# A change to a kernel

A Trainium2 kernel in Tile for eight cores. Each change is traced through the code before it is run; then its result is given, and at the end why.

## The inputs

From the reference program:

~~~python
D_MODEL = 1024
BATCH = 1
SEQ = 1024
DEPTH = 1
EPS = 1e-6
NEG_INF = -1e30
Q_BLOCK = 128
MLA_HEADS = 8
MLA_NOPE = 64
MLA_ROPE = 32
MLA_V = 64
MLA_Q_RANK = 384
MLA_KV_RANK = 256
ROPE_THETA = 10000.0
NSA_HEADS = 8
NSA_KV_HEADS = 2
NSA_REP = NSA_HEADS // NSA_KV_HEADS
NSA_DH = 64
L_CMP = 32
D_CMP = 16
CMP_HID = 128
L_SEL = 64
N_SEL = 16
W_WIN = 512
D_MIX = MLA_HEADS * MLA_V + NSA_HEADS * NSA_DH
NSA_KV = NSA_KV_HEADS * NSA_DH
D_IN = MLA_Q_RANK + MLA_KV_RANK + MLA_ROPE + NSA_HEADS * NSA_DH + 6 * NSA_KV + 3 * NSA_HEADS
D_FF = 2816
CONV_W = 3
kernel_name = 'mla_nsa_hybrid_convffn'
_drawn_inputs = setup_float32
def setup_float32(seed: int = 0) -> dict:
    key = jax.random.key(0)
    ks = jax.random.split(key, 20)
    f32 = jnp.float32
    L = DEPTH
    def nrm(k, shape, fan_in):
        return jax.random.normal(k, shape, f32) * (fan_in ** -0.5)
    def gain(k, shape):
        return 1.0 + 0.01 * jax.random.normal(k, shape, f32)
    return {
        'x': jax.random.normal(ks[0], (BATCH, SEQ, D_MODEL), f32),
        'attn_norm': gain(ks[1], (L, D_MODEL)),
        'w_in': nrm(ks[2], (L, D_MODEL, D_IN), D_MODEL),
        'q_norm': gain(ks[3], (L, MLA_Q_RANK)),
        'kv_norm': gain(ks[4], (L, MLA_KV_RANK)),
        'w_uq': nrm(ks[5], (L, MLA_Q_RANK, MLA_HEADS * (MLA_NOPE + MLA_ROPE)), MLA_Q_RANK),
        'w_ukv': nrm(ks[6], (L, MLA_KV_RANK, MLA_HEADS * (MLA_NOPE + MLA_V)), MLA_KV_RANK),
        'cmp_pos_k': 0.1 * jax.random.normal(ks[7], (L, L_CMP, NSA_DH), f32),
        'cmp_pos_v': 0.1 * jax.random.normal(ks[8], (L, L_CMP, NSA_DH), f32),
        'cmp_k_w1': nrm(ks[9], (L, L_CMP, NSA_DH, CMP_HID), L_CMP * NSA_DH),
        'cmp_k_w2': nrm(ks[10], (L, CMP_HID, NSA_DH), CMP_HID),
        'cmp_v_w1': nrm(ks[11], (L, L_CMP, NSA_DH, CMP_HID), L_CMP * NSA_DH),
        'cmp_v_w2': nrm(ks[12], (L, CMP_HID, NSA_DH), CMP_HID),
        'w_o': nrm(ks[13], (L, D_MIX, D_MODEL), D_MIX),
        'ffn_norm': gain(ks[14], (L, D_MODEL)),
        'w_up': nrm(ks[15], (L, D_MODEL, 2 * D_FF), D_MODEL),
        'conv_w': nrm(ks[16], (L, CONV_W, 2 * D_FF), CONV_W),
        'conv_b': 0.01 * jax.random.normal(ks[17], (L, 2 * D_FF), f32),
        'w_down': nrm(ks[18], (L, D_FF, D_MODEL), D_FF),
        'final_norm': gain(ks[19], (D_MODEL,)),
    }
def setup_float32(seed=0):
    import zlib
    import numpy as np
    out = dict(_drawn_inputs(seed))
    spreads = {}
    factors = {'attn_norm': 8.0,
     'q_norm': 8.0,
     'kv_norm': 8.0,
     'cmp_pos_k': 8.0,
     'ffn_norm': 32.247,
     'conv_b': 32.195,
     'final_norm': 32.258,
     'cmp_pos_v': 8.0}
    for name, (base, spread) in spreads.items():
        noise = np.random.default_rng([zlib.crc32(name.encode()), seed]).standard_normal(out[name].shape)
        drawn = base * np.exp(spread * noise) if base else spread * noise
        out[name] = jnp.asarray(drawn.astype(out[name].dtype))
    for name, factor in factors.items():
        out[name] = (out[name] * factor).astype(out[name].dtype)
    return out
def setup_inputs():
    return {k: jnp.asarray(v).astype(jnp.bfloat16) for k, v in setup_float32(0).items()}
~~~

## The kernel

This version passes the check below. Parts that the changes do not touch are left out, as marked.

~~~python
from contextlib import ExitStack
import numpy as np
import ml_dtypes
import concourse.bass as bass
from concourse import mybir
from concourse.libnrt import get_dma_mask_from_physical, logical_to_physical_core_id
BF = mybir.dt.bfloat16
F32 = mybir.dt.float32
F16 = mybir.dt.float16
AX = mybir.AxisListType
OP = mybir.AluOpType
AF = mybir.ActivationFunctionType
bf16 = ml_dtypes.bfloat16
MS = 256.0
S = 1024
D = 1024
NT = 8
DIN = 1976
H = 8
NCMP = 63
EPS = 1e-6
NEG = -1e30
NFF = 22
NA = 14
G8 = [list(range(8))]
C_CQ, C_CKV, C_KR, C_QN = 0, 384, 640, 672
C_KC, C_VC, C_KS, C_VS, C_KW, C_VW, C_GT = 1184, 1312, 1440, 1568, 1696, 1824, 1952
def input_shard_spec():
    return {}
def _tables():
    t = {}
    i = np.arange(128)
    ident = np.eye(128, dtype=np.float32)
# ... lines 34 to 46 left out
    cc = np.tile(np.concatenate([c, c], 0), (4, 1))
    ss = np.tile(np.concatenate([-s, s], 0), (4, 1))
# ... lines 49 to 64 left out
    t["kaug"] = ka.astype(np.float16)
    kw = ka.copy()
    kw[0] = 0.0
    t["kaugw"] = kw.astype(np.float16)
# ... lines 69 to 72 left out
    t["caug"] = ca.astype(np.float16)
    t["id16"] = ident.astype(np.float16)
    sel = np.zeros((8, 2, 2), np.float32)
    sel[1:] = np.eye(2)
    t["selh"] = sel.astype(bf16)
    return t
def kernel(tc, ins, outs):
    nc = tc.nc
    ET = mybir.EngineType
    with tc.manual_schedule(engines={ET.PE, ET.Activation, ET.DVE, ET.SP}):
        _body(tc, nc, ins, outs)
def _body(tc, nc, ins, outs):
    tb = {k: nc.inline_tensor(v, name="tb_" + k) for k, v in _tables().items()}
    x = ins["x"][0]
    out = outs[0][0]
    w_in = ins["w_in"][0].rearrange("(k p) c -> p k c", p=128)
    w_uq = ins["w_uq"][0].rearrange("(k p) c -> p k c", p=128)
    w_ukv = ins["w_ukv"][0].rearrange("(k p) c -> p k c", p=128)
# ... lines 91 to 93 left out
    V, SC, GP = nc.vector, nc.scalar, nc.gpsimd
    sd, ad = nc.sync.dma_start, nc.scalar.dma_start
    def mm(o, l, r, start, stop):
        nc.tensor.matmul(o, l, r, start=start, stop=stop, skip_group_check=True)
    def act(o, i, f, **kw):
        SC.activation(o, i, f, **kw)
    def after(d, r):
        tc.add_manual_dep(
            d.ins, r.ins.name,
            mybir.DependencyInfo(mybir.DependencyClass.Sync, mybir.DependencyReason.DATA),
            reason="load paced by compute",
        )
        return d
    def row(a):
        return ins[a][0].rearrange("(a b) -> a b", b=128)
    with ExitStack() as es:
        P = es.enter_context(tc.tile_pool(name="P", bufs=1))
        gA = P.tile([128, 112], F32, name="gA")
        epst, mhalf, onef = gA[:, 109:110], gA[:, 110:111], gA[:, 111:112]
        V.memset(epst, EPS)
        V.memset(mhalf, -0.5)
        V.memset(onef, 1.0)
        SC.preload_act_table_set("natural_log_exp_and_others")
        cst = P.tile([128, 128 * 5 + 504 + 8], BF, name="cst")
        ident, ones, mask1, maskw, nident = (cst[:, 128 * a : 128 * a + 128] for a in range(5))
        cmask = cst[:, 640:1144]
        valid = cst[:, 1144:1152]
        id16 = P.tile([128, 128], F16, name="id16")
        x_sb = P.tile([128, D], BF, name="x_sb")
        xh = P.tile([2, D], BF, name="xh")
        selh = P.tile([2, 2], BF, name="selh")
        gB = P.tile([128, 88], F32, name="gB")
        gfin = P.tile([128, D], BF, name="gfin")
        WO = P.tile([128, 8, D], BF, name="WO")
        WUa = P.tile([128, 8, 2, NA * 128], BF, name="WUa")
        R3 = P.tile([128, 8, 130], BF, name="R3")
        S3 = P.tile([128, 8, 130], BF, name="S3")
        xT = P.tile([128, 8, 130], BF, name="xT")
        As = ExitStack()
        A = As.enter_context(tc.tile_pool(name="A", bufs=1, side="right"))
        R1 = A.tile([128, 8, 322], F16, name="R1")
        R2a = A.tile([128, 8, 384], F16, name="R2a")
        R2b = A.tile([128, 8, 392], BF, name="R2b")
        praw = A.tile([16, 2, 128], BF, name="praw")
        W1 = A.tile([128, 2, 16, 128], BF, name="W1")
        w2k = A.tile([128, 64], BF, name="w2k")
        w2v = A.tile([128, 64], BF, name="w2v")
        posT = A.tile([128, 2, 16], BF, name="posT")
        kcmp = A.tile([128, 64], F16, name="kcmp")
        vcmp = A.tile([64, 66], BF, name="vcmp")
        O = A.tile([128, 8, 128], BF, name="O")
        hb = A.tile([128, 2], F32, name="hb")
        graw1 = A.tile([128, 128], BF, name="graw1")
        graw2 = A.tile([128, 128], BF, name="graw2")
        AW = As.enter_context(tc.tile_pool(name="AW", bufs=2, side="right"))
        P1s = ExitStack()
        P1 = P1s.enter_context(tc.tile_pool(name="P1", bufs=1))
        WI = P1.tile([128, 8, DIN], BF, name="WI")
        WQ = P1.tile([128, 3, 768], BF, name="WQ")
        WQN = P1.tile([128, 3, 8, 64], BF, name="WQN")
        WQR = P1.tile([128, 3, 8, 32], BF, name="WQR")
        WKN = P1.tile([128, 2, 8, 64], BF, name="WKN")
        WQS = P1.tile([128, 3, 8, 32], BF, name="WQS")
        WKRS = P1.tile([128, 8, 32], BF, name="WKRS")
        WKV = P1.tile([128, 2, 1024], BF, name="WKV")
        S1 = P1.tile([128, 8, 322], F16, name="S1")
        S2a = P1.tile([64, 8, 384], F16, name="S2a")
        S2b = P1.tile([128, 8, 392], BF, name="S2b")
        rope = P1.tile([128, 256], F32, name="rope")
        gfr = S3[0:1, :, 2:130]
        xn = P1.tile([128, D], F16, name="xn")
        nT = P1.tile([128, 8, 128], F16, name="nT")
        wz = P1.tile([128, 512], BF, name="wz")
        Cs = ExitStack()
        cc = Cs.enter_context(tc.collective(replica_groups=G8, shared_outs=[R1[:], R2a[0:64], R2b[:], R3[:]], sems=4))
        V.memset(wz[:], 0.0)
        sd(out=WI[:, 0:1, 0:672], in_=w_in[:, 0:1, 0:672])
        pid = nc.sync.partition_id()
        sd(out=x_sb[:], in_=x[bass.ds(pid * 128, 128), :])
        ad(out=graw1[0:8], in_=row("attn_norm"))
        ad(out=id16[:], in_=tb["id16"][:, :])
        for k0, k1 in ((1, 3), (3, 5), (5, 8)):
            sd(out=WI[:, k0:k1, 0:672], in_=w_in[:, k0:k1, 0:672])
        sd(out=cst[:, 0:256], in_=tb["cst"][:, 0:256])
        sd(out=graw1[8:11], in_=row("q_norm"))
        sd(out=graw1[11:13], in_=row("kv_norm"))
        sd(out=rope[:], in_=tb["rope"][bass.ds(pid, 1), :, :].rearrange("a p c -> (a p) c"))
        sd(out=WQ[:], in_=w_uq)
        for k in range(0, 8, 4):
            sd(out=WI[:, k : k + 4, 672:1184], in_=w_in[:, k : k + 4, 672:1184])
        sd(out=WKV[:], in_=w_ukv)
        sd(out=graw1[13:21], in_=row("ffn_norm"))
        sd(out=graw1[21:65], in_=row("conv_b"))
        cw = ins["conv_w"][0].rearrange("w (a b) -> w a b", b=128)
        sd(out=graw1[65:109], in_=cw[2])
        sd(out=graw2[0:44], in_=cw[0])
        sd(out=gfr, in_=ins["final_norm"][:].rearrange("(o a b) -> o a b", o=1, b=128))
        sd(out=graw2[44:88], in_=cw[1])
        for k in range(0, 8, 2):
            sd(out=WI[:, k : k + 2, 1184:], in_=w_in[:, k : k + 2, 1184:])
        GP.memset(R2a[64:128, :, :], 0.0)
        GP.memset(R2a[96:128, :, 256:384], MS)
        GP.memset(kcmp[64:128], 0.0)
        sd(out=praw[:, 0, :], in_=ins["cmp_pos_k"][0].rearrange("(a b) d -> a (b d)", b=2))
        sd(out=praw[:, 1, :], in_=ins["cmp_pos_v"][0].rearrange("(a b) d -> a (b d)", b=2))
        sd(out=cst[:, 256:], in_=tb["cst"][:, 256:])
        sd(out=R2a[64:69, :, 0:128], in_=tb["qaug"][bass.ds(pid, 1), :, :].rearrange("a r (s f) -> (a r) s f", f=128))
        sd(out=R2a[64:69, :, 128:256], in_=tb["kaug"][:, :].rearrange("r (s f) -> r s f", f=128))
        sd(out=R2a[64:69, :, 256:384], in_=tb["kaugw"][:, :].rearrange("r (s f) -> r s f", f=128))
        sd(out=kcmp[64:69, :], in_=tb["caug"][:, :])
        PAs = ExitStack()
        PX = PAs.enter_context(tc.psum_pool(name="PX", bufs=2))
        PY = PAs.enter_context(tc.psum_pool(name="PY", bufs=3))
        PZ = PAs.enter_context(tc.psum_pool(name="PZ", bufs=1))
        def warm(n):
            pw = PZ.tile([128, 512], F32, name="pw", tag="acc")
            for _ in range(n):
                mm(pw[:], wz[:, 0:128], wz[:], True, True)
        warm(8)
        junk = S1[:].rearrange("p a b -> p (a b)")[:, 0:D]
        ssx = P1.tile([128, 1], F32, name="ssx")
        ssy = P1.tile([128, 1], F32, name="ssy")
        rsx = P1.tile([128, 1], F32, name="rsx")
        pg0 = PY.tile([128, 8], F32, name="pg0", tag="st")
        mm(pg0[:], graw1[0:8, :], id16[0:8, 0:8], True, True)
        V.tensor_copy(gA[:, 0:8], pg0[:])
        XS = 640
        V.scalar_tensor_tensor(junk[:, XS:], x_sb[:, XS:], 1.0 / D, x_sb[:, XS:], OP.mult, OP.mult, accum_out=ssy[:])
        V.tensor_scalar(ssy[:], ssy[:], EPS, None, OP.add)
        act(junk[:, 0:XS], x_sb[:, 0:XS], AF.Square, accum_out=ssx[:])
        act(rsx[:], ssx[:], AF.Ln, scale=1.0 / D, bias=ssy[:])
        act(rsx[:], rsx[:], AF.Exp, scale=-0.5)
        warm(4)
        for a in range(2):
            V.tensor_scalar(xn[:, a * 512 : a * 512 + 512], x_sb[:, a * 512 : a * 512 + 512], rsx[:], None, OP.mult)
        kr3 = WI[:, :, 640:672].rearrange("p k (a b) -> p k a b", a=2)
        ws3 = WKRS[:].rearrange("p k (a b) -> p k a b", a=2)
        pta = PY.tile([128, 3, 128], F16, name="pta", tag="st")
        ptb = PY.tile([128, 5, 128], F16, name="ptb", tag="st")
        for k in range(8):
            nc.tensor.transpose(pta[:, k, :] if k < 3 else ptb[:, k - 3, :], xn[:, k * 128 : k * 128 + 128], id16[:])
        for k in range(3):
            act(nT[:, k, :], pta[:, k, :], AF.Copy, scale=gA[:, k : k + 1])
        V.tensor_tensor(nT[:, 3:8, :], ptb[:], gA[:, 3:8].unsqueeze(2).to_broadcast([128, 5, 128]), OP.mult)
        GP.tensor_copy(ws3[:, :, 0, :], kr3[:, :, 1, :])
        GP.tensor_copy(ws3[:, :, 1, :], kr3[:, :, 0, :])
        GP.memset(S1[96:128, :, 0:128], 0.0)
        GP.memset(S1[96:128, :, 128:256], MS)
        GP.memset(S1[:, :, 320:322], 1.0)
        z1 = PX.tile([128, 8, 128], F32, name="z1", tag="ps")
        for c in range(5):
            for k in range(8):
                mm(z1[:, c, :], WI[:, k, c * 128 : c * 128 + 128], nT[:, k, :], k == 0, k == 7)
        for k in range(8):
            mm(z1[0:32, 5, :], WI[:, k, 640:672], nT[:, k, :], k == 0, k == 7)
        for k in range(8):
            mm(z1[0:32, 6, :], WKRS[:, k, :], nT[:, k, :], k == 0, k == 7)
        qr4 = WQ[:].rearrange("p k (h c) -> p k h c", h=8)
        kv4 = WKV[:].rearrange("p k (h c) -> p k h c", h=8)
        for k in range(3):
            V.tensor_copy(WQN[:, k, :, :], qr4[:, k, :, 0:64])
            GP.tensor_copy(WQR[:, k, :, :], qr4[:, k, :, 64:96])
            GP.tensor_copy(WQS[:, k, :, 0:16], qr4[:, k, :, 80:96])
            GP.tensor_copy(WQS[:, k, :, 16:32], qr4[:, k, :, 64:80])
        pg = PY.tile([128, 512], BF, name="pg", tag="st")
        nc.tensor.transpose(pg[:, 0:13], graw1[0:13, :], ident[0:13, 0:13])
        sq = S2b[:, 0:5, 0:128]
        act(sq[:, 0:3, :], z1[:, 0:3, :], AF.Square, scale=384.0 ** -0.5)
        act(sq[:, 3:5, :], z1[:, 3:5, :], AF.Square, scale=256.0 ** -0.5)
        nq = PY.tile([128, 4, 128], F32, name="nq", tag="st")
        def nq_mm(k0, k1):
            for t in range(4):
                for k in range(k0, k1):
                    mm(nq[:, t, :], WI[:, k, C_QN + t * 128 : C_QN + t * 128 + 128], nT[:, k, :], k == 0 and t == 0, k == 7)
        nq_mm(0, 4)
        pr = PZ.tile([128, 2, 128], F32, name="pr", tag="acc")
        for c in range(3):
            mm(pr[:, 0, :], ones, sq[:, c, :], c == 0, c == 2)
        for c in range(2):
            mm(pr[:, 1, :], ones, sq[:, 3 + c, :], c == 0, c == 1)
        nq_mm(4, 8)
        rq = P1.tile([128, 2, 128], F32, name="rq")
        act(rq[:], pr[:], AF.Ln, bias=epst)
        act(rq[:], rq[:], AF.Exp, scale=-0.5)
        S2q = S2a[:, :, 0:128].rearrange("p (t e) f -> p t e f", e=2)
        for e in range(2):
            SC.copy(S2q[:, :, e, :], nq[64 * e : 64 * e + 64])
        t1 = P1.tile([128, 2, 128], F32, name="t1")
        cosb, sinb = rope[:, 0:128], rope[:, 128:256]
        krb = P1.tile([32, 1, 128], F16, name="krb")
        V.tensor_tensor(t1[0:32, 0, :], z1[0:32, 5, :], cosb[0:32], OP.mult)
        V.tensor_tensor(t1[0:32, 1, :], z1[0:32, 6, :], sinb[0:32], OP.mult)
        V.tensor_tensor(krb[:, 0, :], t1[0:32, 0, :], t1[0:32, 1, :], OP.add)
        V.tensor_copy(gA[:, 16:21], pg[:, 8:13])
        GP.tensor_copy(S1[64:96, :, 128:256], krb[:].to_broadcast([32, 8, 128]))
        for k in range(2):
            SC.copy(WKN[:, k, :, :], kv4[:, k, :, 0:64])
        cn = P1.tile([128, 5, 128], F16, name="cn")
        for c in range(5):
            V.scalar_tensor_tensor(cn[:, c, :], z1[:, c, :], gA[:, 16 + c : 17 + c], rq[:, c // 3, :], OP.mult, OP.mult)
        pqr = PX.tile([128, 8, 128], F32, name="pqr", tag="ps")
        for t in range(2):
            for k in range(3):
                mm(pqr[:, t, :], WQR[:, k, 4 * t : 4 * t + 4, :].rearrange("p a b -> p (a b)"), cn[:, k, :], k == 0, k == 2)
            for k in range(3):
                mm(pqr[:, 2 + t, :], WQS[:, k, 4 * t : 4 * t + 4, :].rearrange("p a b -> p (a b)"), cn[:, k, :], k == 0, k == 2)
        pq = PZ.tile([128, 4, 128], F32, name="pq", tag="acc")
        for t in range(4):
            for k in range(3):
                mm(pq[:, t, :], WQN[:, k, 2 * t : 2 * t + 2, :].rearrange("p a b -> p (a b)"), cn[:, k, :], k == 0, k == 2)
        pk = [PY.tile([128, 2, 128], F32, name="pk%d" % a, tag="st") for a in range(2)]
        for t in range(4):
            for k in range(2):
                mm(pk[t // 2][:, t % 2, :], WKN[:, k, 2 * t : 2 * t + 2, :].rearrange("p a b -> p (a b)"), cn[:, 3 + k, :], k == 0, k == 1)
        pv = PY.tile([128, 8, 64], F32, name="pv", tag="st")
        for k in range(2):
            mm(pv[:], cn[:, 3 + k, :], kv4[:, k, :, 64:128], k == 0, k == 1)
        t2 = P1.tile([128, 4, 128], F32, name="t2")
        V.tensor_tensor(t2[:, 0:2, :], pqr[:, 0:2, :], cosb.unsqueeze(1).to_broadcast([128, 2, 128]), OP.mult)
        V.tensor_tensor(t2[:, 2:4, :], pqr[:, 2:4, :], sinb.unsqueeze(1).to_broadcast([128, 2, 128]), OP.mult)
        S1r = S1[64:96, :, 0:128].rearrange("p (t e) f -> p t e f", e=4)
        S1q = S1[0:64, :, 0:128].rearrange("p (t e) f -> p t e f", e=2)
        S1k = S1[0:64, :, 128:256].rearrange("p (t e) f -> p t e f", e=2)
        for j in range(4):
            eng = GP if j < 2 else V
            eng.tensor_tensor(S1r[:, :, j, :], t2[32 * j : 32 * j + 32, 0:2, :], t2[32 * j : 32 * j + 32, 2:4, :], OP.add)
        for e in range(2):
            SC.copy(S1q[:, :, e, :], pq[64 * e : 64 * e + 64])
        for e in range(2):
            V.tensor_copy(S1k[:, 0:2, e, :], pk[0][64 * e : 64 * e + 64])
            SC.copy(S1k[:, 2:4, e, :], pk[1][64 * e : 64 * e + 64])
        SC.copy(S1[:, :, 256:320], pv[:])
        inc = cc.remote_dma_broadcast_einops(R1[:], S1[:], remote_sem=cc.sems[0], rearrange="R p S f -> S p R f")
        sd(out=w2k[:], in_=ins["cmp_k_w2"][0])
        sd(out=w2v[:], in_=ins["cmp_v_w2"][0])
        s0 = (pid * 128 + 1022) % 1024
        sd(out=xh[:], in_=x[bass.ds(s0, 2), :])
        sd(out=selh[:], in_=tb["selh"][bass.ds(pid, 1), :, :].rearrange("a p c -> (a p) c"))
# ... lines 332 to 336 left out
        nk = PX.tile([128, 2, 128], F32, name="nk", tag="ps")
        nc_ = PX.tile([128, 2, 128], F32, name="nc_", tag="ps")
        nv = PZ.tile([128, 512], F32, name="nv", tag="acc")
        for k0 in range(0, 8, 2):
            for t, i, c in ((nk, 0, C_KS), (nk, 1, C_KW), (nc_, 0, C_KC), (nc_, 1, C_VC)):
                for k in (k0, k0 + 1):
                    mm(t[:, i, :], WI[:, k, c : c + 128], nT[:, k, :], k == 0 and i == 0, k == 7)
            for k in (k0, k0 + 1):
                mm(nv[:, 0:128], nT[:, k, :], WI[:, k, C_VS : C_VS + 128], k == 0, k == 7)
                mm(nv[:, 128:280], nT[:, k, :], WI[:, k, C_VW : C_VW + 152], False, k == 7)
        for g in range(2):
            r = slice(64 * g, 64 * g + 64)
            V.tensor_copy(S2a[:, 4 * g, 128:384].rearrange("p (a b) -> p a b", a=2), nk[r, :, :])
        for g in range(2):
            V.tensor_copy(
                S2a[:, 4 * g + 1 : 4 * g + 4, 128:384], S2a[:, 4 * g : 4 * g + 1, 128:384].to_broadcast([64, 3, 256])
            )
        cc.remote_dma_broadcast_einops(R2a[0:64], S2a[:], remote_sem=cc.sems[1], rearrange="R p S f -> S p R f")
        cc.wait_inc(cc.sems[0], inc, acquire=[R1[:]])
        for g in range(2):
            r = slice(64 * g, 64 * g + 64)
            SC.copy(S2b[0:64, 4 * g, 0:256].rearrange("p (a b) -> p a b", a=2), nc_[r, :, :])
            SC.copy(S2b[64:128, 4 * g, 0:256].rearrange("p (a b) -> p a b", a=2)[:, :, 0:127], nc_[r, :, 1:128])
            GP.tensor_copy(
                S2b[:, 4 * g + 1 : 4 * g + 4, 0:256], S2b[:, 4 * g : 4 * g + 1, 0:256].to_broadcast([128, 3, 256])
            )
        for g in range(2):
            V.tensor_copy(
                S2b[:, 4 * g, 256:386].rearrange("p (b c) -> p b c", c=65)[:, :, 0:64],
                nv[:, 0:256].rearrange("p (b g c) -> p b g c", b=2, g=2)[:, :, g, :],
            )
        for g in range(2):
            V.tensor_copy(
                S2b[:, 4 * g + 1 : 4 * g + 4, 256:386], S2b[:, 4 * g : 4 * g + 1, 256:386].to_broadcast([128, 3, 130])
            )
        s2done = V.tensor_copy(S2b[:, :, 386:389], nv[:, 256:280].rearrange("p (h c) -> p h c", c=3))
# ... lines 373 to 375 left out
        after(sd(out=W1[:, 0], in_=ins["cmp_k_w1"][0].rearrange("(a b) d e -> (b d) a e", b=2)), s2done)
        after(sd(out=W1[:, 1], in_=ins["cmp_v_w1"][0].rearrange("(a b) d e -> (b d) a e", b=2)), s2done)
        after(sd(out=WO[0:64], in_=w_o[0:512, :].rearrange("(h p) c -> p h c", p=64)), s2done)
        sd(out=WO[64:128], in_=w_o[512:1024, :].rearrange("(h p) c -> p h c", p=64))
        P1s.close()
        PD = es.enter_context(tc.tile_pool(name="PD", bufs=1, reuse_waits="tile"))
        WD = PD.tile([128, NFF, D], BF, name="WD")
        WUb = PD.tile([128, 8, 2, (NFF - NA) * 128], BF, name="WUb")
        def up_piece(c, b, gate=None):
            t, base = (WUa, 0) if c < NA else (WUb, NA)
            o = b * 2816 + c * 128
            dst = t[:, :, b, (c - base) * 128 : (c - base + 2) * 128]
            d = sd(out=dst, in_=w_up[:, :, o : o + 256])
            if gate is not None:
                after(d, gate)
        def dn_piece(c, n):
            sd(out=WD[:, c : c + n, :], in_=w_dn[:, c : c + n, :])
        pieces = []
        for c in range(0, NA, 2):
            pieces += [lambda g, c=c: up_piece(c, 0, g), lambda g, c=c: up_piece(c, 1, g)]
        gat = A.tile([128, 8, 3], F32, name="gat")
        osum = A.tile([128, 8, 64], F32, name="osum")
        class Br:
            pass
        def mk(tag, q, k, v, mrow, scale, win, norm):
            b = Br()
            b.q, b.k, b.v, b.mrow, b.scale, b.win, b.norm = q, k, v, mrow, scale, win, norm
            b.tag = tag
            b.nm = A.tile([128, 8], BF, name="nm" + tag)
            return b
        def p1_step(b, qt):
            lo = max(0, qt - 4) if b.win else 0
            ps = PX.tile([128, 1024], F32, name="ps", tag="ps")
            for c0 in range(lo, qt + 1, 4):
# ... lines 410 to 414 left out
                if lowm:
                    mm(ps[:, 0:128], ident, maskw, False, not last)
                if last:
                    mm(ps[:, o1 - 128 : o1], ident, mask1, False, True)
            n = (qt + 1 - lo) * 128
            b.red = V.tensor_reduce(b.nm[:, qt : qt + 1], ps[:, 0:n], axis=AX.X, op=OP.max)
        def pm_step(b, g):
            pm = PY.tile([128, 512], F32, name="pm", tag="st")
            for qt in range(4 * g, 4 * g + 4):
                mm(pm[0:1, (qt % 4) * 128 : (qt % 4) * 128 + 128], b.nm[:, qt : qt + 1], nident, True, True)
            SC.copy(b.mrow(g), pm[0:1, :].rearrange("p (a f) -> p a f", a=4))
        def p2_step(b, g, kt):
            q0 = max(kt, 4 * g)
            q1 = min(kt + 5, 4 * g + 4) if b.win else 4 * g + 4
            st = PY.tile([128, 512], F32, name="st", tag="st")
            n = (q1 - q0) * 128
            diag = kt >= 4 * g
            wlow = b.win and 4 * g <= kt + 4 < 4 * g + 4
            mm(st[:, 0:n], b.k(kt, kt + 1), b.q(q0, q1), True, not (diag or wlow))
            if diag:
                mm(st[:, 0:128], mask1, ident, False, not wlow)
            if wlow:
                mm(st[:, n - 128 : n], maskw, ident, False, True)
            pt = AW.tile([128, 512], BF, name="pt", tag="pt", bufs=6)
            act(pt[:, 0:n], st[:, 0:n], AF.Exp, scale=b.scale)
            def pv():
                if kt == 0:
                    b.acc = PZ.tile([128, 4, 65], F32, name="acc", tag="acc")
                acc = b.acc
                for qt in range(q0, q1):
                    mm(acc[:, qt % 4, :], pt[:, (qt - q0) * 128 : (qt - q0) * 128 + 128], b.v(kt),
                       kt == 0 and qt == q0, kt == qt)
                if kt == 4 * g + 3:
                    b.norm(acc, g)
            return pv
        def bc(r):
            return r.unsqueeze(2).to_broadcast([128, 4, 64])
        def norm_mla(acc, g):
            rec = AW.tile([128, 4], F32, name="rec", tag="rec")
            V.reciprocal(rec[:], acc[:, :, 64])
            for i in range(4):
                act(O[:, 4 * g + i, 0:64], acc[:, i, 0:64], AF.Copy, scale=rec[:, i : i + 1])
        def norm_nsa(gi, final):
            def f(acc, g):
                gs = slice(4 * g, 4 * g + 4)
                rec = AW.tile([128, 4], F32, name="rec", tag="rec")
                V.reciprocal(rec[:], acc[:, :, 64])
                V.tensor_tensor(rec[:], rec[:], gat[:, gs, gi], OP.mult)
                if final:
                    for qt in range(4 * g, 4 * g + 4):
                        V.scalar_tensor_tensor(
                            O[:, qt, 64:128], acc[:, qt % 4, 0:64], rec[:, qt % 4 : qt % 4 + 1], osum[:, qt, :],
                            OP.mult, OP.add,
                        )
                    transposes(g)
                else:
                    V.tensor_tensor(osum[:, gs, :], acc[:, :, 0:64], bc(rec[:]), OP.mult)
            return f
        s3ops = [None]
        def pad(n):
            pw = PX.tile([128, 1024], F32, name="pw2", tag="ps")
            for _ in range(n):
                mm(pw[:, 0:512], WO[:, 0, 0:128], WO[:, 0, 0:512], True, True)
        def transposes(g):
            if g == 0:
                pad(2)
            po = PY.tile([128, 4, 128], BF, name="po", tag="st")
            for qt in range(4):
                nc.tensor.transpose(po[:, qt, :], O[:, 4 * g + qt, :], ident)
            V.tensor_copy(S3[:, 4 * g : 4 * g + 2, 2:130], po[:, 0:2, :])
            SC.copy(S3[:, 4 * g + 2 : 4 * g + 4, 2:130], po[:, 2:4, :])
            n = 4 if g == 0 else 3
            s3ops[0] = GP.tensor_copy(S3[:, 4 * g + 1 : 4 * g + 1 + n, 0:2], S3[:, 4 * g : 4 * g + n, 128:130])
        GP.memset(S3[:, 0:1, 0:2], 0.0)
        kcv = R2b[:, :, 0:256].rearrange("p s (b n l) -> p s b n l", b=2, l=16)
        def xt_step(m0):
            n = min(3, 8 - m0)
            px = PY.tile([128, 3, 130], F32, name="px", tag="st")
            for m in range(n):
                c = slice((m0 + m) * 128, (m0 + m) * 128 + 128)
                mm(px[:, m, 2:130], x_sb[:, c], ident, True, True)
                mm(px[:, m, 0:2], xh[:, c], selh[:], True, True)
            V.tensor_copy(xT[:, m0 : m0 + n, :], px[:, 0:n, :])
        def gfin_step(n):
            pgf = PY.tile([128, 512], F32, name="pgf", tag="st")
            mm(pgf[:], ones[0:1, :], gfr[:, 4 * n : 4 * n + 4, :], True, True)
            SC.copy(gfin[:, n * 512 : n * 512 + 512], pgf[:])
        def gab_step():
            pg2 = PY.tile([128, 512], BF, name="pg2", tag="st")
            nc.tensor.transpose(pg2[:, 0:109], graw1[0:109, :], ident[0:109, 0:109])
            nc.tensor.transpose(pg2[:, 128:216], graw2[0:88, :], ident[0:88, 0:88])
            V.tensor_copy(gA[:, 8:16], pg2[:, 13:21])
            V.tensor_copy(gA[:, 21:109], pg2[:, 21:109])
            V.tensor_copy(gB[:], pg2[:, 128:216])
        def comp_0():
            pgp = PY.tile([128, 32], BF, name="pgp", tag="st")
            for b in range(2):
                nc.tensor.transpose(pgp[:, b * 16 : b * 16 + 16], praw[:, b, :], ident[0:16, 0:16])
            SC.copy(posT[:].rearrange("p a b -> p (a b)"), pgp[:])
            return
        def comp_00():
            ph = PX.tile([128, 1024], F32, name="ph", tag="ps")
            for b in range(2):
                for l in range(16):
                    mm(ph[:, 512 * b : 512 * b + 1], W1[:, b, l, :], posT[:, b, l : l + 1], l == 0, l == 15)
            V.tensor_copy(hb[:], ph[:].rearrange("p (a b) -> p a b", a=2)[:, :, 0])
        def comp_h(b, q):
            if b == 0 and q == 0:
                comp_a.ph = PX.tile([128, 1024], F32, name="ph", tag="ps")
            for l in range(8 * q, 8 * q + 8):
                o = 512 * b + (1 if l < 8 else 0)
                mm(comp_a.ph[:, o : o + 64], W1[:, b, l, :], kcv[:, :, b, :, (2 * l) % 16], l == 0, l == 15)
        def comp_a():
            ph = comp_a.ph
            hu = A.tile([128, 2, 63], F32, name="hu")
            for b in range(2):
                V.tensor_scalar(hu[:, b, :], ph[:, 512 * b + 1 : 512 * b + 64], hb[:, b : b + 1], None, OP.add)
            ha = A.tile([128, 2, 63], F32, name="ha")
            GP.tensor_tensor(ha[:], hu[:], hu[:], OP.mult)
            GP.tensor_scalar(ha[:], ha[:], 0.044715, 1.0, OP.mult, OP.add)
            GP.tensor_tensor(ha[:], ha[:], hu[:], OP.mult)
            GP.tensor_scalar(ha[:], ha[:], -26.0, None, OP.max)
            comp_a.h = (hu, ha)
        def gates():
            act(gat[:], gat[:], AF.Exp, scale=-1.0)
            act(gat[:], gat[:], AF.Ln, bias=onef)
            act(gat[:], gat[:], AF.Exp, scale=-1.0)
        def comp_b():
            hu, ha = comp_a.h
            act(ha[:], ha[:], AF.Exp, scale=-2.0 * float(np.sqrt(2.0 / np.pi)))
            act(ha[:], ha[:], AF.Ln, bias=onef)
            act(ha[:], ha[:], AF.Exp, scale=-1.0)
            hg = A.tile([128, 2, 63], BF, name="hg")
            GP.tensor_tensor(hg[:], ha[:], hu[:], OP.mult)
            comp_a.hg = hg
        def comp_c():
            hg = comp_a.hg
            pc = PY.tile([128, 512], F32, name="pc", tag="st")
            mm(pc[0:64, 0:63], w2k[:], hg[:, 0, :], True, True)
            mm(pc[0:63, 128:192], hg[:, 1, :], w2v[:], True, True)
            V.tensor_copy(kcmp[0:64, 0:63], pc[0:64, 0:63])
            GP.memset(vcmp[:, 64:66], 1.0)
            V.tensor_copy(vcmp[0:63, 0:64], pc[0:63, 128:192])
        def comp_d():
            psc = PY.tile([128, 512], F32, name="psc", tag="st")
            for qt in range(8):
                mm(psc[:, qt * 63 : qt * 63 + 63], R2a[0:69, qt, 0:128], kcmp[0:69, 0:63], qt == 0, False)
            mm(psc[:, 0:504], ident, cmask, False, True)
            cm = A.tile([128, 8], F32, name="cm")
            cpr = A.tile([128, 8, 63], BF, name="cpr")
            V.tensor_reduce(cm[:], psc[:, 0:504].rearrange("p (a b) -> p a b", b=63), axis=AX.X, op=OP.max)
            V.tensor_scalar(cm[:], cm[:], -0.125, None, OP.mult)
            for qt in range(8):
                act(cpr[:, qt, :], psc[:, qt * 63 : qt * 63 + 63], AF.Exp, scale=0.125, bias=cm[:, qt : qt + 1])
            comp_a.cpr = cpr
        def comp_e():
            cpr = comp_a.cpr
            ptc = PY.tile([64, 8, 128], BF, name="ptc", tag="st")
            for qt in range(8):
                nc.tensor.transpose(ptc[0:63, qt, :], cpr[:, qt, :], ident)
            pcT = A.tile([64, 8, 128], BF, name="pcT")
            SC.copy(pcT[0:63], ptc[0:63])
            comp_a.pcT = pcT
        def comp_f():
            pcT = comp_a.pcT
            for g in range(2):
                gs = slice(4 * g, 4 * g + 4)
                acc = PY.tile([128, 4, 65], F32, name="accc", tag="st")
                for qt in range(4 * g, 4 * g + 4):
                    mm(acc[:, qt % 4, :], pcT[0:63, qt, :], vcmp[0:63, 0:65], True, True)
                rec = AW.tile([128, 4], F32, name="rec", tag="rec")
                V.reciprocal(rec[:], acc[:, :, 64])
                V.tensor_tensor(rec[:], rec[:], gat[:, gs, 0], OP.mult)
                V.tensor_tensor(rec[:], rec[:], valid[:, gs], OP.mult)
                tmp = AW.tile([128, 4, 64], F32, name="tmp", tag="tmp")
                V.tensor_tensor(tmp[:], acc[:, :, 0:64], bc(rec[:]), OP.mult)
                GP.tensor_tensor(osum[:, gs, :], tmp[:], osum[:, gs, :], OP.add)
        bm = mk("m", lambda a, b: R1[:, a:b, 0:128], lambda a, b: R1[:, a:b, 128:256],
                lambda k: R1[:, k, 256:321], lambda g: R1[96:97, 4 * g : 4 * g + 4, 0:128],
                96.0 ** -0.5, False, norm_mla)
        bs = mk("s", lambda a, b: R2a[:, a:b, 0:128], lambda a, b: R2a[:, a:b, 128:256],
                lambda k: R2b[:, k, 256:321], lambda g: R2a[64:65, 4 * g : 4 * g + 4, 0:128],
                0.125, False, norm_nsa(1, False))
        bw = mk("w", lambda a, b: R2a[:, a:b, 0:128], lambda a, b: R2a[:, a:b, 256:384],
                lambda k: R2b[:, k, 321:386], lambda g: R2a[96:97, 4 * g : 4 * g + 4, 0:128],
                0.125, True, norm_nsa(2, True))
        GP.tensor_scalar(gat[:], R2b[:, :, 386:389], -42.0, None, OP.max)
        order = (
            "PPPPPPMPSPSVSPSVVMVPPSSSPSSPVVVSVPVPCSVCPVCMCMCSCCSVSPSPSSPV"
            "CSPVSVVSVSCSVVVSMCPVVVSSPPPSSVSSCVVVSMVVCSVSVSSSVSVVVV"
        )
        gs = [(bm, 0), (bm, 1), (bs, 1), (bs, 0), (bw, 1), (bw, 0)]
        q1 = [(b, qt) for b, g in gs for qt in range(4 * g, 4 * g + 4)]
        qm = list(gs)
        q2 = [(b, g, kt) for b, g in gs for kt in range(4 * g + 4)]
        comp = [
            comp_0, comp_00, lambda: comp_h(0, 0), lambda: comp_h(0, 1), lambda: comp_h(1, 0),
            lambda: (comp_h(1, 1), comp_a()), gates, comp_b, comp_c, comp_d, comp_e, comp_f,
        ]
        gab_step()
        for n in range(2):
            gfin_step(n)
        for m0 in (0, 3, 6):
            xt_step(m0)
        pvq = []
        for u in order:
            if u == "P":
                bb, qt = q1.pop(0)
                p1_step(bb, qt)
                if pieces and bb is not bm:
                    pieces.pop(0)(bb.red)
            elif u == "M":
# ... lines 627 to 629 left out
            elif u == "V":
                pvq.pop(0)()
            else:
                comp.pop(0)()
        assert not (q1 or qm or q2 or comp or pvq)
        s3done = s3ops[0]
        for p in pieces:
            p(bw.red)
        inc = cc.remote_dma_broadcast_einops(R3[:], S3[:], remote_sem=cc.sems[3], rearrange="R p S f -> S p R f")
        cc.wait_inc(cc.sems[3], inc, acquire=[R3[:]])
        Cs.close()
        for c in range(NA, NFF, 2):
            up_piece(c, 0, s3done if c == NA else None)
            up_piece(c, 1)
            dn_piece(4 * ((c - NA) // 2), 4)
# ... lines 645 to 649 left out
        dn = [PD2.tile([128, 512], F32, name="dn%d" % a) for a in range(2)]
        F = es.enter_context(tc.tile_pool(name="F", bufs=1, side="right"))
        FW = es.enter_context(tc.tile_pool(name="FW", bufs=3, side="right"))
        PU = es.enter_context(tc.psum_pool(name="PU", bufs=3))
        hn = F.tile([128, 8, 130], F16, name="hn")
        hr = F.tile([128, 8, 130], BF, name="hr")
        h16 = F.tile([128, 8, 130], F16, name="h16")
        hsq = F.tile([128, 8, 130], BF, name="hsq")
        rs = F.tile([128, 130], F32, name="rs")
        G = F.tile([128, 8, D], BF, name="G")
        PHs = ExitStack()
        PH = PHs.enter_context(tc.psum_pool(name="PH", bufs=1))
        hT = [PH.tile([128, 512], F32, name="hT%d" % b) for b in range(3)] + [dn[0]]
        grp = [(0, 3), (3, 6), (6, 7), (7, 8)]
        def hv(m):
            i = min(m // 3, 2) + (m == 7)
            o = (m - grp[i][0]) * 130
            return hT[i][:, o : o + 130]
        def hg(i):
            n = grp[i][1] - grp[i][0]
            return hT[i][:, 0 : n * 130].rearrange("p (m f) -> p m f", f=130)
        for i, (a, z) in enumerate(grp):
            mm(hT[i][:, 0 : (z - a) * 130], ident, xT[:, a:z, :].rearrange("p a b -> p (a b)"), True, False)
        for _ in range(4):
            mm(dn[1][:], WO[:, 0, 0:128], WO[:, 0, 0:512], True, True)
# ... lines 675 to 677 left out
        def sqr(i):
            a, z = grp[i]
            act(hsq[:, a:z, :], hg(i), AF.Square)
        def cp16(i):
            a, z = grp[i]
            V.tensor_copy(h16[:, a:z, :], hg(i))
        def hng(i):
            a, z = grp[i]
            V.tensor_tensor(hn[:, a:z, :], hg(i), gA[:, 8 + a : 8 + z].unsqueeze(2).to_broadcast([128, z - a, 130]), OP.mult)
        hng(0)
        sqr(0)
        hng(1)
        V.tensor_scalar(hn[:, 6, :], hv(6), gA[:, 14:15], None, OP.mult)
        sqr(1)
        act(hn[:, 7, :], hv(7), AF.Copy, scale=gA[:, 15:16])
        sqr(3)
        sqr(2)
# ... lines 695 to 698 left out
        def bank():
            p = ring[(turn[0] // 3) % 2]
            turn[0] += 1
            return p.tile([128, 512], F32, name="pu", tag="pu")
        def up(j, rhs):
            pu = []
            wu, jw = (WUa, j) if j < NA else (WUb, j - NA)
            for b in range(2):
                t = bank()
                for k in range(8):
                    mm(t[:, 0:130], wu[:, k, b, jw * 128 : jw * 128 + 128], rhs[:, k, :], k == 0, k == 7)
                pu.append(t)
            return pu
        def scaled(pu):
            us = FW.tile([128, 2, 130], F32, name="us", tag="us")
            for b in range(2):
                V.tensor_tensor(us[:, b, :], pu[b][:, 0:130], rs[:], OP.mult)
            return [us[:, 0, :], us[:, 1, :]]
        def ident_conv(j, u):
            cv = FW.tile([128, 2, 128], F32, name="cv", tag="cv", bufs=5)
            for b in range(2):
                jj = j + b * NFF
                act(cv[:, b, :], u[b][:, 0:128], AF.Identity, bias=gA[:, 21 + jj : 22 + jj], scale=gB[:, jj : jj + 1])
            return cv
        def conv(j, u, cv):
            for o in (1, 2):
                for b in range(2):
                    jj = j + b * NFF
                    w = gB[:, 44 + jj : 45 + jj] if o == 1 else gA[:, 65 + jj : 66 + jj]
                    if b and j < 2:
                        tp = FW.tile([128, 128], F32, name="tp", tag="tp", bufs=2)
                        GP.tensor_scalar(tp[:], u[b][:, o : o + 128], w, None, OP.mult)
                        GP.tensor_tensor(cv[:, b, :], tp[:], cv[:, b, :], OP.add)
                    else:
                        V.scalar_tensor_tensor(cv[:, b, :], u[b][:, o : o + 128], w, cv[:, b, :], OP.mult, OP.add)
            return cv
        def gate(j, cv):
            if j == 0:
                SC.preload_act_table_set("silu_and_others")
            sg = FW.tile([128, 128], F32, name="sg", tag="sg")
            act(sg[:], cv[:, 0, :], AF.Silu)
            at = FW.tile([128, 128], BF, name="at", tag="at", bufs=7)
            GP.tensor_tensor(at[:], sg[:], cv[:, 1, :], OP.mult)
            return at
        def down(j, at):
            for n in range(2):
                mm(dn[n][:], at[:], WD[:, j, n * 512 : n * 512 + 512], False, j == NFF - 1)
# ... lines 746 to 779 left out
        of = F.tile([128, D], BF, name="of")
        dg = F.tile([128, 2, 512], F32, name="dg")
        jk = hsq[:].rearrange("p a b -> p (a b)")[:, 0:D].rearrange("p (a b) -> p a b", a=2)
        fs = F.tile([128, 4], F32, name="fs")
# ... lines 784 to 818 left out
~~~

## The check

Each version is built for the chip and then run in the instruction-level simulator with its race detector on. The run must end, and the outputs must be finite and agree with the reference within bounds. A version can fail by a data race, a semaphore race, a deadlock, NaN or inf, wrong values, a read of memory that it has not written, or a refusal by the build. The simulator fills memory that was never written with NaN and refuses most reads of bytes that still belong to an earlier tile. Tile gives a tile its slot at its first write; tiles of one tag take their slots in the order in which the code first writes them, while other ready work may be reordered; a deadlock over slots is found when the kernel is built.

## Change 1, to the kernel above

~~~diff
--- before.py
+++ after.py
@@ -167,12 +167,11 @@
         Cs = ExitStack()
         cc = Cs.enter_context(tc.collective(replica_groups=G8, shared_outs=[R1[:], R2a[0:64], R2b[:], R3[:]], sems=4))
         V.memset(wz[:], 0.0)
-        sd(out=WI[:, 0:1, 0:672], in_=w_in[:, 0:1, 0:672])
         pid = nc.sync.partition_id()
         sd(out=x_sb[:], in_=x[bass.ds(pid * 128, 128), :])
         ad(out=graw1[0:8], in_=row("attn_norm"))
         ad(out=id16[:], in_=tb["id16"][:, :])
-        for k0, k1 in ((1, 3), (3, 5), (5, 8)):
+        for k0, k1 in ((0, 2), (2, 5), (5, 8)):
             sd(out=WI[:, k0:k1, 0:672], in_=w_in[:, k0:k1, 0:672])
         sd(out=cst[:, 0:256], in_=tb["cst"][:, 0:256])
         sd(out=graw1[8:11], in_=row("q_norm"))
@@ -216,13 +215,13 @@
         rsx = P1.tile([128, 1], F32, name="rsx")
         pg0 = PY.tile([128, 8], F32, name="pg0", tag="st")
         mm(pg0[:], graw1[0:8, :], id16[0:8, 0:8], True, True)
-        V.tensor_copy(gA[:, 0:8], pg0[:])
         XS = 640
         V.scalar_tensor_tensor(junk[:, XS:], x_sb[:, XS:], 1.0 / D, x_sb[:, XS:], OP.mult, OP.mult, accum_out=ssy[:])
         V.tensor_scalar(ssy[:], ssy[:], EPS, None, OP.add)
         act(junk[:, 0:XS], x_sb[:, 0:XS], AF.Square, accum_out=ssx[:])
         act(rsx[:], ssx[:], AF.Ln, scale=1.0 / D, bias=ssy[:])
         act(rsx[:], rsx[:], AF.Exp, scale=-0.5)
+        V.tensor_copy(gA[:, 0:8], pg0[:])
         warm(4)
         for a in range(2):
             V.tensor_scalar(xn[:, a * 512 : a * 512 + 512], x_sb[:, a * 512 : a * 512 + 512], rsx[:], None, OP.mult)
@@ -244,6 +243,10 @@
         for c in range(5):
             for k in range(8):
                 mm(z1[:, c, :], WI[:, k, c * 128 : c * 128 + 128], nT[:, k, :], k == 0, k == 7)
+            if c == 1:
+                pg = PY.tile([128, 512], BF, name="pg", tag="st")
+                nc.tensor.transpose(pg[:, 0:13], graw1[0:13, :], ident[0:13, 0:13])
+                V.tensor_copy(gA[:, 16:21], pg[:, 8:13])
         for k in range(8):
             mm(z1[0:32, 5, :], WI[:, k, 640:672], nT[:, k, :], k == 0, k == 7)
         for k in range(8):
@@ -255,23 +258,24 @@
             GP.tensor_copy(WQR[:, k, :, :], qr4[:, k, :, 64:96])
             GP.tensor_copy(WQS[:, k, :, 0:16], qr4[:, k, :, 80:96])
             GP.tensor_copy(WQS[:, k, :, 16:32], qr4[:, k, :, 64:80])
-        pg = PY.tile([128, 512], BF, name="pg", tag="st")
-        nc.tensor.transpose(pg[:, 0:13], graw1[0:13, :], ident[0:13, 0:13])
         sq = S2b[:, 0:5, 0:128]
+        t2 = P1.tile([128, 4, 128], F32, name="t2")
+        zq = t2[:, 0:3, :]
         act(sq[:, 0:3, :], z1[:, 0:3, :], AF.Square, scale=384.0 ** -0.5)
         act(sq[:, 3:5, :], z1[:, 3:5, :], AF.Square, scale=256.0 ** -0.5)
+        for c in range(3):
+            act(zq[:, c, :], z1[:, c, :], AF.Copy, scale=gA[:, 16 + c : 17 + c])
         nq = PY.tile([128, 4, 128], F32, name="nq", tag="st")
         def nq_mm(k0, k1):
             for t in range(4):
                 for k in range(k0, k1):
                     mm(nq[:, t, :], WI[:, k, C_QN + t * 128 : C_QN + t * 128 + 128], nT[:, k, :], k == 0 and t == 0, k == 7)
-        nq_mm(0, 4)
         pr = PZ.tile([128, 2, 128], F32, name="pr", tag="acc")
         for c in range(3):
             mm(pr[:, 0, :], ones, sq[:, c, :], c == 0, c == 2)
         for c in range(2):
             mm(pr[:, 1, :], ones, sq[:, 3 + c, :], c == 0, c == 1)
-        nq_mm(4, 8)
+        nq_mm(0, 8)
         rq = P1.tile([128, 2, 128], F32, name="rq")
         act(rq[:], pr[:], AF.Ln, bias=epst)
         act(rq[:], rq[:], AF.Exp, scale=-0.5)
@@ -284,12 +288,12 @@
         V.tensor_tensor(t1[0:32, 0, :], z1[0:32, 5, :], cosb[0:32], OP.mult)
         V.tensor_tensor(t1[0:32, 1, :], z1[0:32, 6, :], sinb[0:32], OP.mult)
         V.tensor_tensor(krb[:, 0, :], t1[0:32, 0, :], t1[0:32, 1, :], OP.add)
-        V.tensor_copy(gA[:, 16:21], pg[:, 8:13])
         GP.tensor_copy(S1[64:96, :, 128:256], krb[:].to_broadcast([32, 8, 128]))
         for k in range(2):
             SC.copy(WKN[:, k, :, :], kv4[:, k, :, 0:64])
         cn = P1.tile([128, 5, 128], F16, name="cn")
-        for c in range(5):
+        V.tensor_tensor(cn[:, 0:3, :], zq, rq[:, 0:1, :].to_broadcast([128, 3, 128]), OP.mult)
+        for c in range(3, 5):
             V.scalar_tensor_tensor(cn[:, c, :], z1[:, c, :], gA[:, 16 + c : 17 + c], rq[:, c // 3, :], OP.mult, OP.mult)
         pqr = PX.tile([128, 8, 128], F32, name="pqr", tag="ps")
         for t in range(2):
@@ -308,7 +312,6 @@
         pv = PY.tile([128, 8, 64], F32, name="pv", tag="st")
         for k in range(2):
             mm(pv[:], cn[:, 3 + k, :], kv4[:, k, :, 64:128], k == 0, k == 1)
-        t2 = P1.tile([128, 4, 128], F32, name="t2")
         V.tensor_tensor(t2[:, 0:2, :], pqr[:, 0:2, :], cosb.unsqueeze(1).to_broadcast([128, 2, 128]), OP.mult)
         V.tensor_tensor(t2[:, 2:4, :], pqr[:, 2:4, :], sinb.unsqueeze(1).to_broadcast([128, 2, 128]), OP.mult)
         S1r = S1[64:96, :, 0:128].rearrange("p (t e) f -> p t e f", e=4)
@@ -357,7 +360,7 @@
             r = slice(64 * g, 64 * g + 64)
             SC.copy(S2b[0:64, 4 * g, 0:256].rearrange("p (a b) -> p a b", a=2), nc_[r, :, :])
             SC.copy(S2b[64:128, 4 * g, 0:256].rearrange("p (a b) -> p a b", a=2)[:, :, 0:127], nc_[r, :, 1:128])
-            GP.tensor_copy(
+            (GP if g == 0 else V).tensor_copy(
                 S2b[:, 4 * g + 1 : 4 * g + 4, 0:256], S2b[:, 4 * g : 4 * g + 1, 0:256].to_broadcast([128, 3, 256])
             )
         for g in range(2):
@@ -494,7 +497,7 @@
                 c = slice((m0 + m) * 128, (m0 + m) * 128 + 128)
                 mm(px[:, m, 2:130], x_sb[:, c], ident, True, True)
                 mm(px[:, m, 0:2], xh[:, c], selh[:], True, True)
-            V.tensor_copy(xT[:, m0 : m0 + n, :], px[:, 0:n, :])
+            SC.copy(xT[:, m0 : m0 + n, :], px[:, 0:n, :])
         def gfin_step(n):
             pgf = PY.tile([128, 512], F32, name="pgf", tag="st")
             mm(pgf[:], ones[0:1, :], gfr[:, 4 * n : 4 * n + 4, :], True, True)
@@ -600,22 +603,18 @@
                 0.125, True, norm_nsa(2, True))
         GP.tensor_scalar(gat[:], R2b[:, :, 386:389], -42.0, None, OP.max)
         order = (
-            "PPPPPPMPSPSVSPSVVMVPPSSSPSSPVVVSVPVPCSVCPVCMCMCSCCSVSPSPSSPV"
-            "CSPVSVVSVSCSVVVSMCPVVVSSPPPSSVSSCVVVSMVVCSVSVSSSVSVVVV"
+            "CPCPCPPCPCPMPPSSSPVSVMVVPPSSSPSVVCSVCMCCSCSCSCCVVSVVVPPSPSPSCP"
+            "SPVMPPVVSCVVSSSSCVSPMVVPPCPSSVVVSVSMSCVSSVVSSVSVVVSSVSVVVV"
         )
-        gs = [(bm, 0), (bm, 1), (bs, 1), (bs, 0), (bw, 1), (bw, 0)]
+        gs = [(bm, 0), (bm, 1), (bs, 1), (bs, 0), (bw, 0), (bw, 1)]
         q1 = [(b, qt) for b, g in gs for qt in range(4 * g, 4 * g + 4)]
         qm = list(gs)
         q2 = [(b, g, kt) for b, g in gs for kt in range(4 * g + 4)]
         comp = [
-            comp_0, comp_00, lambda: comp_h(0, 0), lambda: comp_h(0, 1), lambda: comp_h(1, 0),
+            lambda: gfin_step(0), lambda: gfin_step(1), lambda: xt_step(0), lambda: xt_step(3), lambda: xt_step(6),
+            comp_0, comp_00, gab_step, lambda: comp_h(0, 0), lambda: comp_h(0, 1), lambda: comp_h(1, 0),
             lambda: (comp_h(1, 1), comp_a()), gates, comp_b, comp_c, comp_d, comp_e, comp_f,
         ]
-        gab_step()
-        for n in range(2):
-            gfin_step(n)
-        for m0 in (0, 3, 6):
-            xt_step(m0)
         pvq = []
         for u in order:
             if u == "P":
~~~

### Trace

1. The diff, in order.
   - The `WI[:, k0:k1, 0:672]` load becomes three DMAs, (0,2),(2,5),(5,8).
   - The copy of `pg0` into `gA[:, 0:8]` moves after the Exp of `rsx`.
   - `pg` (PY, tag `st`), its transpose and the copy to `gA[:, 16:21]` move into the `z1` loop at c == 1.
   - `t2` is created earlier, and `zq = t2[:, 0:3, :]` receives three scaled ACT copies of `z1`.
   - `nq_mm` runs once, after `pr`.
   - `cn[:, 0:3]` comes from one `V.tensor_tensor`.
   - The S2b broadcast for g == 1 moves to V.
   - The `xT` evacuation moves to SC.
   - The order string, `gs` (bw 0 before bw 1) and the `comp` list change, and the five setup steps become C units.

2. `WI`: the ranges cover k = 0..7 once, columns 0:672. Columns 672: are loaded by the unchanged loops. Every `z1` read finds its bytes.

3. `gA[:, 0:8]`: its first readers are `act(nT[:, k, :], pta..., scale=gA[:, k : k + 1])` and the V op on `gA[:, 3:8]`, both later in the code. Between old and new place nothing reads it. `pg0` keeps its bank slightly longer. Tag `st` has three slots: `pg0`, `pta`, `ptb`, then `pg` as fourth, which needs `pg0` freed. That release is the V copy preceding `xn`, so it does not depend on `pg`. Closed.

4. `pg` inside the loop. Does the transpose disturb the open `z1` accumulation? `z1` is 8*128*4 = 4096 B, two banks; c = 0..3 lie in the first. `pg` is a PY tile, in a different bank. The c == 1 chain has ended at k == 7, and c == 2 begins with start. The Trainium skill says a starting matmul clears bits, not data, so the finished sums for c = 0, 1 survive. Inputs: `graw1[0:13]` is filled by the loads of rows 0:8, 8:11, 11:13, and `ident` by `cst[:, 0:256]`, all issued earlier. Output and input are BF as before. Columns 8:13 go to gA 16:21 before any reader of those columns.

5. `zq`. Writer: `act(zq[:, c, :], z1[:, c, :], AF.Copy, scale=gA[:, 16 + c : 17 + c])`, c = 0, 1, 2. gA 16..18 come from graw1 rows 8..10, which is q_norm. PSUM input, SBUF F32 output and a [128,1] scale are legal on ACT. Reader: `V.tensor_tensor(cn[:, 0:3, :], zq, rq[:, 0:1, :].to_broadcast([128, 3, 128]), OP.mult)`, shapes [128,3,128]. The old code used `rq[:, c // 3, :]`, index 0 for c = 0..2, so (z*g)*rq is the same F32 product. For c = 3, 4 the old line remains with index 1. Is `zq` overwritten too early? `V.tensor_tensor(t2[:, 0:2, :], pqr...)` follows the `cn` read on V and depends on `pqr`, made from `cn`. `t2` keeps its size, so space does not grow.

6. `z1` is read by ACT and by V (rows 5, 6, then 3, 4). Could they collide in a bank? The Tile notes say same-bank accesses of two engines within a tensor are serialised. That closes it.

7. `nq_mm(0, 8)`: start only at t = 0, k = 0. At t = 1, k = 0 the bits of those columns are clear, so it overwrites, and k = 1..7 add. At t = 3 the same holds. `nq` is exactly one 2 KiB bank. `pr` is in PZ, so no shared bank. Its columns 128:256 start after the first three-term chain ended.

8. S2b, g == 1: V reads `S2b[:, 4:5, 0:256]` and writes slots 5..7. V may access SBUF, and the extents equal those GP used. The two SC copies leave columns 127 and 255 of partitions 64:128 unwritten; whoever fills column 255 is in lines not printed, and the read set is unchanged. Can V now wait in a circle? V waits for SC, whose copies follow `cc.wait_inc(cc.sems[0], ...)`; that increment comes from S1 broadcasts issued earlier on every core and needs nothing V does later. No cycle.

9. `SC.copy(xT...)`: F32 PSUM to BF SBUF, legal on ACT. n = 3, 3, 2; both matmuls fill columns 0:130 of each m. `gfr` aliases `S3[0:1, :, 2:130]`; `gfin_step` is now C1 and C2, while S3's columns 2:130 are first overwritten in `transposes`. Closed.

10. Order counts. Line one, 62 letters: P17 M3 S16 V12 C14. Line two, 58: P7 M3 S20 V24 C4. Totals are P24, M6, S36, V36, C18, and `comp` now has 5 + 3 + 10 = 18 entries. The final assert holds.

11. Does any S run before its row is written, or M before its maxima? P counts at the six Ms: 6, 9, 12, 18, 21, 24, against the needed 4, 8, 12, 16, 20, 24. S counts at the Ms: 0, 4, 9, 17, 23, 27, against the allowed 0, 4, 12, 20, 24, 28. All hold; the tight ones are S4 before M2 and P12 before M3. The bodies of M and S are left out, so they are taken as unchanged.

12. Tiles outstanding: S minus V peaks at 5, for example S12 with V7, S17 with V12, S22 with V17. `pt` has bufs=6. V never exceeds S. `comp_h(0,0)` is C9 and `comp_a` is C12; only S and C letters lie between, so no PX tile is demanded while `ph` is held. PZ `acc` is released by each norm before the next kt == 0.

13. Comp dependencies. `posT` is C6 before C7; `hb` is C7 before C12; `gates` is C13 before V8, and the first NSA norm is V20. `comp_d` is C16, after M4 as in the old order, so row 64 of R2a is in the same state. `comp_f` is C18, adding into all of `osum`: bs1 wrote its half at V20, bs0 at V24, and C18 follows V24. The first final norm is V28. This is the closest ordering, and it holds. `gab_step` is C8; gA 8:16, 21:109 and gB are read only in the FFN.

14. Swapped bw groups: bw 0 has kt 0..3, bw 1 kt 0..7. `transposes(0)` copies edges 0..3 into 1..4, `transposes(1)` 4..6 into 5..7; sources and targets (columns 128:130 and 0:2) are independent of which comes first. `s3ops[0]` is now the later copy of g = 1, which only paces loads. `pieces` has 14 entries for 16 non-bm P units, so it empties as before.

15. Nothing remains open in the printed lines. The riskiest new access is `zq` sharing `t2`, closed by the V read into `cn` preceding the `t2` writes. Next is `comp_f` against `osum`, closed by C18 lying between V24 and V28. The forecast is a pass, with residual doubt on the omitted lines.

Verdict before the run: it passes the check (chance of passing: 91 in 100).

### Result

The version passed the check.

## Why change 1 passed

A near version read memory that it had not written, or went out of bounds:

~~~text
concourse.bass_interp.WorkerFailure: Worker process crashed during simulation: 1 (exit code 1), 2 (exit code 1), 3 (exit code 1), 4 (exit code 1), 5 (exit code 1), 6 (exit code 1), 7 (exit code 1), 8 (exit code 1)
Worker 1 raised RuntimeError: Attempt to read data for sbuf tensor osum_527 (id: 59) accessed memory that's uninitialized
(The other workers' errors are in this exception's `raised`, and on stderr.)
~~~

From that version to this one:

~~~diff
--- before.py
+++ after.py
@@ -498,5 +498,5 @@
                 mm(px[:, m, 2:130], x_sb[:, c], ident, True, True)
                 mm(px[:, m, 0:2], xh[:, c], selh[:], True, True)
-            V.tensor_copy(xT[:, m0 : m0 + n, :], px[:, 0:n, :])
+            SC.copy(xT[:, m0 : m0 + n, :], px[:, 0:n, :])
         def gfin_step(n):
             pgf = PY.tile([128, 512], F32, name="pgf", tag="st")
@@ -604,15 +604,15 @@
         GP.tensor_scalar(gat[:], R2b[:, :, 386:389], -42.0, None, OP.max)
         order = (
-            "PPPPPPMPSPSVSPSVVMVPPSSSPSSPVVVSVPVPCSVCPVCMCMCSCCSVSPSPSSPVCS"
-            "PVSVVSVSCSVVVSMCPVVVSCSPPPSSCVSSCVCVVSMVCVCSVSCVSSSCVSVVVV"
+            "CPCPCPPCPCPMPPSSSPVSVMVVPPSSSPSVVCSVCMCCSCSCSCCVVSVVVPPSPSPSCP"
+            "SPVMPPVVSCVVSSSSCVSPMVVPPCPSSVVVSVSMSCVSSVVSSVSVVVSSVSVVVV"
         )
-        gs = [(bm, 0), (bm, 1), (bs, 1), (bs, 0), (bw, 1), (bw, 0)]
+        gs = [(bm, 0), (bm, 1), (bs, 1), (bs, 0), (bw, 0), (bw, 1)]
         q1 = [(b, qt) for b, g in gs for qt in range(4 * g, 4 * g + 4)]
         qm = list(gs)
         q2 = [(b, g, kt) for b, g in gs for kt in range(4 * g + 4)]
         comp = [
-            comp_0, comp_00, lambda: comp_h(0, 0), lambda: comp_h(0, 1), lambda: comp_h(1, 0),
-            lambda: (comp_h(1, 1), comp_a()), gates, comp_b, comp_c, comp_d, comp_e, comp_f, gab_step,
             lambda: gfin_step(0), lambda: gfin_step(1), lambda: xt_step(0), lambda: xt_step(3), lambda: xt_step(6),
+            comp_0, comp_00, gab_step, lambda: comp_h(0, 0), lambda: comp_h(0, 1), lambda: comp_h(1, 0),
+            lambda: (comp_h(1, 1), comp_a()), gates, comp_b, comp_c, comp_d, comp_e, comp_f,
         ]
         pvq = []
~~~

The rule comes from the code, and the message shows its breach. `comp_f` adds in place, `GP.tensor_tensor(osum[:, gs, :], tmp[:], osum[:, gs, :], OP.add)`, for both halves. The halves get their first values from `V.tensor_tensor(osum[:, gs, :], acc[:, :, 0:64], bc(rec[:]), OP.mult)`: bs 1 at the 20th V, bs 0 at the 24th. The `order` string and the place in `comp` decide which comes first in the code.

In the passing version `comp_f` is the 18th C. It is the last letter of `VSMSC`: 24 V and 28 S precede it. The first final norm, bw 0, reads `osum` at the 28th V, so the window is after V24 and before V28, and C18 lies in it.

In the near version `comp_f` is the 12th entry, and the 12th C (`SCSPPPSSC`) has only 23 V before it. The bs 0 half of `osum` was still unwritten, which matches "osum_527 ... uninitialized". The message names the tensor, not the instruction, but `comp_f` is the only reader of `osum` in the printed code that stands before a first writer of its bytes: the final norms of that version come at the 32nd and 36th V. The `xT` hunk touches no byte of `osum`.

On a chip. No chip run of this version is shown, and a pass in the simulator leaves that open.

The trace in hindsight. The forecast was right. Step 13 decided it: "C18 follows V24", before V28; recounted, both hold.
Step 1 is false: "the five setup steps become C units"; they are six, one `gab_step`, two `gfin_step`, three `xt_step`.
Step 8 is right that V waits for SC and that the copies stand after `cc.wait_inc` in the code, but false in making them wait for that increment: the copies read `nc_` and write S2b, and the wait holds later accesses to R1, not to these two buffers, so it delays neither.
Step 11 is false in "the tight ones are S4 before M2 and P12 before M3": P24 before M6, needed 24, is equally tight, and so are the 0 S before M1, allowed 0.
Step 15 ranks `zq` above `comp_f`; the near run failed on `osum`.
Steps 8 and 11 rest partly on left-out lines; the pass settles those doubts for the simulator only.

To carry over. When a hand-written issue order or its step list is permuted, count for each in-place accumulation that every first writer of the buffer precedes it and every final reader follows it.
